# A change to a kernel

A Trainium2 kernel in raw Bass. Each change is traced through the code before it is run; then its result is given, and at the end why.

## The inputs

From the reference program:

~~~python
D_MODEL = 1024
BATCH = 1
SEQ = 512
DEPTH = 2
DEC_BATCH = 8
DEC_SEQ = 1
PAST_LEN = 4096
PAGE_SIZE = 128
N_EVEN = (DEPTH + 1) // 2
N_ODD = DEPTH // 2
CHUNK = 64
CONV_W = 4
EPS = 1e-6
DN_HEADS = 4
DN_DK = 128
DN_DV = 128
DN_QK = DN_HEADS * DN_DK
DN_V = DN_HEADS * DN_DV
DN_CONV_DIM = 2 * DN_QK + DN_V
SSM_HEADS = 8
SSM_P = 64
SSM_INNER = SSM_HEADS * SSM_P
SSM_GROUPS = 2
SSM_N = 128
SSM_CONV_DIM = SSM_INNER + 2 * SSM_GROUPS * SSM_N
MIX_EVEN = DN_V + SSM_INNER
IN_EVEN = DN_CONV_DIM + 2 * DN_HEADS + DN_V + SSM_INNER + SSM_CONV_DIM + SSM_HEADS
GLA_HEADS = 4
GLA_DK = 128
GLA_DV = 256
GLA_K = GLA_HEADS * GLA_DK
GLA_V = GLA_HEADS * GLA_DV
GLA_LR = 16
GLA_NORMALIZER = 16.0
IN_ODD = 2 * GLA_K + 2 * GLA_V + GLA_LR
PEER_HEADS = 8
PEER_DQ = 256
PEER_NKEYS = 128
PEER_TOPK = 16
PEER_N = PEER_NKEYS * PEER_NKEYS
PEER_BLOCK = 256
kernel_name = "hybrid_gdn_ssd_gla_peer_step"
~~~

The reference program's inputs, by name, type and shape:

~~~text
x_prompt: float32 [1, 512, 1024]
x_sample: float32 [8, 1, 1024]
state_dn_conv: float32 [1, 8, 3, 1536]
state_dn: float32 [1, 8, 4, 128, 128]
state_ssm_conv: float32 [1, 8, 3, 1024]
state_ssm: float32 [1, 8, 8, 64, 128]
state_gla: float32 [1, 8, 4, 128, 256]
ln_mix: float32 [2, 1024]
ln_ffn: float32 [2, 1024]
ln_final: float32 [1024]
w_in_even: float32 [1, 1024, 3600]
w_out_even: float32 [1, 1024, 1024]
dn_conv_w: float32 [1, 4, 1536]
dn_a_log: float32 [1, 4]
dn_dt_bias: float32 [1, 4]
dn_norm_w: float32 [1, 128]
ssm_conv_w: float32 [1, 4, 1024]
ssm_conv_b: float32 [1, 1024]
ssm_a_log: float32 [1, 8]
ssm_dt_bias: float32 [1, 8]
ssm_d: float32 [1, 8]
ssm_norm_w: float32 [1, 512]
w_in_odd: float32 [1, 1024, 3088]
gla_w_gate2: float32 [1, 16, 512]
gla_b_gate: float32 [1, 512]
gla_norm_w: float32 [1, 256]
w_out_odd: float32 [1, 1024, 1024]
peer_w_q: float32 [2, 1024, 2048]
peer_keys1: float32 [2, 8, 128, 128]
peer_keys2: float32 [2, 8, 128, 128]
peer_u: float32 [2, 16384, 1024]
peer_v: float32 [2, 16384, 1024]
~~~

## The kernel

This version passes the check below. Parts that the changes do not touch are left out, as marked.

~~~python
import concourse.bass as bass
from concourse import mybir
from contextlib import ExitStack
P = 128
D = 1024
KD = D // P
NP_TOK = 512
NS_TOK = 8
T = 520
EPS = 1e-6
NKEY = 128
TOPK = 16
PH = 8
NEXP = NKEY * NKEY
NPICK = PH * TOPK
RING = 7
SMALL = 8
DIAGS = 4
WSLOTS = 3
STEPS = 138
LEVELS = 7
GC = 32
BIG = 1e30
IDENT, ONES, CAUSAL, STRICT, LEVEL0 = 0, 1, 2, 3, 4
GLAMASK = LEVEL0 + LEVELS
NMASK = GLAMASK + 1
NLOADS = 11
GEMMS = [("even_in", 28), ("even_out", 8), ("query0", 16), ("odd_in", 24), ("odd_out", 8), ("query1", 16)]
BLOCKS = dict(GEMMS)
BASE = {name: sum(b for _, b in GEMMS[:k]) for k, (name, _) in enumerate(GEMMS)}
NBLOCKS = sum(BLOCKS.values())
S = 4
PAIR_AT = (0, 256)
PAIR_N = (256, 264)
MAXN = 264
TILE_AT = (0, 128, 256, 384, 512)
ROWS = (P, P, P, P, NS_TOK)
ORDER = [(name, p) for names in (("even_in", "even_out", "query0"), ("odd_in", "odd_out", "query1"))
         for p in range(2) for name in names]
FIRST_BLOCK = {k: sum(BLOCKS[n] for n, _ in ORDER[:i]) for i, k in enumerate(ORDER)}
UNITS = [(L, t) for L in range(2) for t in (0, 1, S, 2, 3)]
COUNT = [NS_TOK if t == S else NPICK for _, t in UNITS]
FIRST = [sum(COUNT[:u]) for u in range(len(UNITS) + 1)]
HSLOT = (0, 1, 0, 1, 2)
BEFORE = {u: [v for v in range(u) if HSLOT[UNITS[v][1]] == HSLOT[UNITS[u][1]]][-1:] for u in range(len(UNITS))}
END = 1 << 30
EVEN_B, ODD_A, ODD_B = 0, 259, 521
RATE = 6
TOPK_AT = [(-1, 1, -1), (0, 5, 127), (209, 6, 255), (237, 6, 263), (264, 5, 391),
           (423, 3, 519), (521, 5, 647), (723, 6, 775), (751, 6, 783), (785, 3, 911)]
def even_slot(p, off):
    return min(EVEN_B + off, FIRST[2] - 1) if p else -1
def odd_slot(p, off):
    return min(ODD_B + off, FIRST[7] - 1) if p else min(ODD_A + off, FIRST[5] - 1)
def topk_slot(u, off):
    at, _, limit = TOPK_AT[u]
    return -1 if u == 0 else min(at + off, limit)
def step_off(u, i):
    return 5 + i // TOPK_AT[u][1]
def done_off(j):
    return (KD * j + KD - 1) // RATE
E_NORM, E_IN, E_GATE, E_L2, E_SCAN, E_SCAN_LEN = 0, 8, 46, 52, 56, 37
E_SAMPLE, E_MIX, E_OUT, E_QUERY = 130, 162, 169, 186
O_NORM, O_IN, O_GK, O_SCAN, O_SCAN_LEN = 0, 13, 46, 54, 18
O_SAMPLE = 90
O_MIX, O_OUT, O_QUERY = (91, 130), (99, 138), (116, 155)
class Strand:
    def __init__(self, work):
        self.work = work
        self.slot = next(work, END)
    def upto(self, now):
        while self.slot <= now:
            self.slot = next(self.work, END)
def build_program(nc, io):
    f32, u32 = mybir.dt.float32, mybir.dt.uint32
    ALU = mybir.AluOpType
    ACT = mybir.ActivationFunctionType
    X = mybir.AxisListType.X
    with ExitStack() as ctx:
        def sb(name, shape, dt=f32):
            return ctx.enter_context(nc.sbuf_tensor(name, shape, dt))
        sems = {}
        def sem(name):
            if name not in sems:
                sems[name] = ctx.enter_context(nc.semaphore(name))
            return sems[name]
        xT = sb("xT", [P, KD, T])
        wring = sb("wring", [P, WSLOTS, KD, P])
        masks = sb("masks", [P, NMASK, P])
        ln = sb("ln", [P, 5, KD])
        iota = sb("iota", [P, TOPK])
        oneh = sb("oneh", [P, NS_TOK * NS_TOK])
        eps = sb("eps", [P, 4])
        conv_w = sb("conv_w", [P, 20, 4])
        conv_b = sb("conv_b", [P, 20])
        small_w = sb("small_w", [P, KD, 16])
        glr_w = sb("glr_w", [P, KD, 16])
        small_b = sb("small_b", [P, 16])
        a_log = sb("a_log", [P, 12])
        head_w = sb("head_w", [P, 16])
        gate2 = sb("gate2", [17, 512])
        ps = ctx.enter_context(nc.psum_tensor("ps", [P, 8, 512], f32))
        ident = masks[:, IDENT, :]
        ones = masks[:, ONES, :]
        causal = masks[:, CAUSAL, :]
        def mask4(k):
            return masks[:, k:k + 1, :].to_broadcast([P, 4, P])
        def bank4(bank):
            return ps[:, bank, :].rearrange("p (h i) -> p h i", h=4)
        ring = sb("ring", [P, RING, 2 * D])
        htok = sb("htok", [P, 3, D])
        otok = sb("otok", [P, D])
        diag = sb("diag", [P, DIAGS, P])
        picked = sb("picked", [P, 2, NPICK], u32)
        gates = sb("gates", [P, 2, NPICK])
        ids = sb("ids", [P, 2, NPICK])
        tail_gate = sb("tail_gate", [P, NS_TOK])
        tail_pick = sb("tail_pick", [P, NS_TOK], u32)
        pre = sb("pre", [P, SMALL])
        act_v = sb("act_v", [P, SMALL])
        gated = sb("gated", [P, SMALL])
        hT = sb("hT", [P, KD, MAXN])
        state = sb("state", [P, 1024])
        s_dn = state[:, 0:512].rearrange("p (h c) -> p h c", h=4)
        s_ssm = state[:, 512:1024]
        s_gla = state[:, :].rearrange("p (h c) -> p h c", h=4)
        KEEP = 8912
        keep = sb("keep", [P, KEEP])
        SCRATCH = 11400
        scratch = sb("scratch", [P, SCRATCH])
        class Region:
            def __init__(self, of, size, at=0):
                self.of, self.at, self.end = of, at, size
            def take(self, *shape, dt=f32):
                n = 1
                for x in shape:
                    n *= x
                v = self.of[:, self.at:self.at + n]
                self.at += n
                assert self.at <= self.end, (self.at, self.end)
                if dt != f32:
                    v = v.bitcast(dt)
                if len(shape) == 2:
                    v = v.rearrange("p (a b) -> p a b", a=shape[0])
                if len(shape) == 3:
                    v = v.rearrange("p (a b c) -> p a b c", a=shape[0], b=shape[1])
                return v
        ev = Region(keep, KEEP)
        conv = ev.take(20, MAXN)
        gz = ev.take(8, MAXN)
        hist = ev.take(20, 3)
        tail_c = ev.take(3, 20)
        g_raw = ev.take(5, 16)
        g_abs = ev.take(5, 16)
        g_sp = ev.take(5, 16)
        g12 = ev.take(5, 12)
        beta = ev.take(5, 4)
        neg_a = ev.take(12)
        norm_at = ev.at
        stage = ev.take(2, MAXN + 3)
        x_new = ev.take(20, NS_TOK)
        sc = Region(scratch, SCRATCH)
        dec = sc.take(12, P)
        erow = sc.take(12, P)
        (nmat, qkt, kbt, kout, vb, pmat, xmat, vt, qi, xd, xo) = [sc.take(4, P) for _ in range(11)]
        kb, wt, vn = vt, vt, xmat
        nl = sc.take(4, 512)
        btk = sc.take(2, P)
        eend = sc.take(12)
        gct = sc.take(12)
        egc = sc.take(12)
        b_e = sc.take(4)
        xd8, xo8 = [v.rearrange("p b (a c) -> p (b a) c", a=2) for v in (xd, xo)]
        cv = Region(scratch, SCRATCH)
        buf_c = cv.take(3, 20, NS_TOK)
        new_c = cv.take(3, 20, NS_TOK)
# ... lines 177 to 227 left out
        FINAL = ((0, 256, 7, 792), (256, 128, 9, 916), (384, 136, 10, END - 1))
        def norm_no(k, p):
            return 8 + p if k == 4 else 4 * (k // 2) + 2 * p + k % 2
        def norm_cols(k, p):
            return FINAL[p][0:2] if k == 4 else (PAIR_AT[p], PAIR_N[p])
        def norm_slot(k, p):
            if k == 4:
                return lambda off: FINAL[p][3] + off if p < 2 else END - 1
            if k < 2:
                base = E_NORM if k == 0 else E_OUT
                return lambda off: even_slot(p, base + off)
            base = O_NORM if k == 2 else O_OUT[p]
            return lambda off: odd_slot(p, base + off)
        def square_off(k, c):
            return c if k % 2 == 0 else done_off(c) + 1
        def even_scan(n):
            return lambda off: even_slot(n // 2, E_SCAN + E_SCAN_LEN * (n % 2) + off)
        def odd_scan(n):
            return lambda off: odd_slot(n // 2, O_SCAN + O_SCAN_LEN * (n % 2) + off)
        block = ctx.enter_context(nc.Block())
        @block.sync
        def _(sp):
            n = 0
            for dst, src in ((masks[:, :, :], io["masks"]), (xT[:, :, :], io["xT"]), (ln[:, :, :], io["ln"]),
                             (conv_w[:, :, :], io["conv_w"]), (conv_b[:, :], io["conv_b"]),
                             (small_w[:, :, :], io["small_w"]), (glr_w[:, :, :], io["glr_w"]),
                             (head_w[:, :], io["head_w"]), (gate2[:, :], io["gate2"]),
                             (small_b[:, :], io["small_b"].to_broadcast([P, 16])),
                             (a_log[:, :], io["a_log"].to_broadcast([P, 12]))):
                sp.dma_start(dst, src).then_inc(sem("params"), 16)
                n += 1
            assert n == NLOADS
# ... lines 260 to 267 left out
        def _(pool):
            LAG = RING
            def even(p):
                def at(off):
                    return even_slot(p, off + LAG)
# ... lines 273 to 309 left out
                def at(off):
                    return odd_slot(p, off + LAG)
# ... lines 312 to 333 left out
            def mixers():
                for layer in (even, odd):
                    for p in range(2):
                        yield from layer(p)
                for p in range(3):
                    yield norm_slot(4, p)(20 + LAG)
                    pool.wait_ge(sem("h_ready"), norm_no(4, p) + 1)
                    c0, n = norm_cols(4, p)
                    pool.dma_start(io["o_y"][:, :, c0:c0 + n], y_out[p]).then_inc(sem("y_stored"), 16)
# ... lines 343 to 345 left out
            front.upto(-1)
            for u, (L, t) in enumerate(UNITS):
                if t == S:
                    pool.wait_ge(sem("tail_chosen"), L + 1)
                else:
                    pool.wait_ge(sem("chosen"), u + 1)
                for k in range(COUNT[u]):
                    g = FIRST[u] + k
                    index = tail_pick[:, k:k + 1] if t == S else picked[:, HSLOT[t], k:k + 1]
                    if g >= RING:
                        pool.wait_ge(sem("v_done"), g - RING + 1)
                    pool.indirect_dma_start(
                        out=ring[:, g % RING, :], out_offset=None, in_=io["uv"][L],
# ... lines 359 to 368 left out
        def _(pe):
            def mm(out, lhsT, rhs, start=True, stop=True):
                return pe.matmul(out, lhsT, rhs, start=start, stop=stop)
            def norm(k, p):
                n = norm_cols(k, p)[1]
                yield norm_slot(k, p)(square_off(k, KD - 1) + 1)
                pe.wait_ge(sem("squares_added"), (norm_no(k, p) + 1) * KD)
                mm(ps[:, 2, 0:n], ones, nacc[:, 0:n]).then_inc(sem("ssq_ready"), 1)
# ... lines 377 to 392 left out
            def scan_even(n):
                slot = even_scan(n)
                at = 128 * (n % 2)
                def col(b):
                    return conv[:, b, at:at + P]
# ... lines 398 to 408 left out
                for h in range(4):
                    last = mm(ps[:, 6, h * P:(h + 1) * P], beta[:, n, h:h + 1].to_broadcast([P, P]), ident)
                last.then_inc(sem("rows_ready"), 1)
                yield slot(6)
# ... lines 413 to 422 left out
                for h in range(4):
                    last = pe.transpose(ps[:, 3, h * P:(h + 1) * P], col(4 + h), ident)
                last.then_inc(sem("kk_ready"), 1)
                yield slot(9)
                pe.wait_ge(sem("p0_ready"), n + 1)
                for h in range(4):
                    last = pe.transpose(ps[:, 7, h * P:(h + 1) * P], pmat[:, h, :], ident)
                last.then_inc(sem("x0_ready"), 1)
                yield slot(10)
                for h in range(4):
                    last = pe.transpose(ps[:, 4, h * P:(h + 1) * P], col(8 + h), ident)
                last.then_inc(sem("kk_ready"), 1)
                for l in range(1, LEVELS):
# ... lines 436 to 448 left out
                    if l == 2:
                        for j in range(2):
                            mm(ps[:, 5, j * P:(j + 1) * P], col(16 + j), col(18 + j))
                        for j in range(2):
                            pe.transpose(ps[:, 5, 256 + j * P:256 + (j + 1) * P], col(16 + j), ident)
                    if l == 3:
                        for b in range(4):
                            last = pe.transpose(ps[:, 6, b * P:(b + 1) * P], col(12 + b), ident)
                        last.then_inc(sem("ssm_mm"), 1)
                    if l < LEVELS - 1:
# ... lines 459 to 495 left out
            ROW_BANK = (2, 3, 6, 7)
            def sample_even():
                def slot(off):
                    return even_slot(1, E_SAMPLE + off)
# ... lines 500 to 514 left out
                for b in range(NS_TOK):
# ... lines 516 to 518 left out
                    for h in range(4):
                        last = mm(ps[:, ROW_BANK[b % 4], h * P:(h + 1) * P], sm_r[:, h, b:b + 1].to_broadcast([P, P]), ident)
                    last.then_inc(sem("delta_rows"), 1)
                yield slot(16)
# ... lines 523 to 529 left out
                for b in range(NS_TOK):
# ... lines 531 to 533 left out
                    for k in range(4):
                        last = mm(ps[:, ROW_BANK[b % 4], k * P:(k + 1) * P], sm_xd[:, k, b:b + 1].to_broadcast([P, P]), ident)
                    last.then_inc(sem("x_rows"), 1)
                yield slot(29)
# ... lines 538 to 586 left out
            def scan_odd(n):
# ... lines 588 to 596 left out
                for b in range(8):
                    if b % 4 == 0:
                        yield slot(1 + b // 4)
                    last = pe.transpose(ps[:, 3 + b // 4, (b % 4) * P:(b % 4 + 1) * P], oproj[:, 8 + b, at:at + P], ident)
                last.then_inc(sem("v_mm"), 1)
                yield slot(3)
# ... lines 603 to 606 left out
                for h in range(4):
                    last = pe.transpose(ps[:, 6, h * P:(h + 1) * P], kc[:, h, :], ident)
                last.then_inc(sem("gatt_mm"), 1)
                yield slot(5)
# ... lines 611 to 631 left out
            def sample_odd():
                def slot(off):
                    return odd_slot(1, O_SAMPLE + off)
# ... lines 635 to 637 left out
                for q in range(4):
                    if q:
                        pe.wait_ge(sem("gla_states_new"), q)
                    for b in range(2):
                        for h in range(4):
                            if h % 2 == 0:
                                yield slot(1 + 9 * q + 2 * b + h // 2)
                            for k in range(2):
                                o = (h * 2 + k) * P
                                last = mm(ps[:, 2 + 2 * b + o // 512, o % 512:o % 512 + P],
                                          oproj[:, 8 + 2 * h + k, 256 + 2 * q + b:256 + 2 * q + b + 1].to_broadcast([P, P]),
                                          ident)
                    last.then_inc(sem("gla_rows"), 1)
                    yield slot(8 + 9 * q)
# ... lines 652 to 693 left out
            def mixers():
                pe.wait_ge(sem("params"), 16 * NLOADS)
                for layer in (even, odd):
                    for p in range(2):
                        yield from layer(p)
                for p in range(3):
                    yield from norm(4, p)
            def choice():
                for u, (L, t) in enumerate(UNITS):
                    rows, p = ROWS[t], t >= 2
                    at = TILE_AT[t] - PAIR_AT[p]
                    yield topk_slot(u, 0)
                    pe.wait_ge(sem("keys_loaded"), 16 * (2 * L + p + 1))
                    name = f"query{L}"
                    pe.wait_ge(sem("gemm_free"), FIRST_BLOCK[name, int(p)] + BLOCKS[name])
                    if u:
                        pe.wait_ge(sem("htok_ready"), u)
                    if t == 3:
                        pe.wait_ge(sem("dotted"), FIRST[u - 1])
                    for k in range(2 * PH):
                        if k % 4 == 0:
                            yield topk_slot(u, k // 4)
                        last = mm(ps[0:rows, 4 + k // 4, (k % 4) * P:(k % 4 + 1) * P], query[:, k, at:at + rows], keys[:, k, :])
                    last.then_inc(sem("score_mm"), 1)
                    yield topk_slot(u, 5)
                    pe.wait_ge(sem("score_ready"), u + 1)
                    for c in range(KD):
                        last = pe.transpose(ps[0:rows, 4 + c // 4, (c % 4) * P:(c % 4 + 1) * P], hT[:, c, at:at + rows], ident)
                    last.then_inc(sem("htok_mm"), 1)
                    if t == S:
                        yield topk_slot(u, step_off(u, STEPS - 1))
                        pe.wait_ge(sem("chosen"), u + 1)
                        pe.wait_ge(sem("htok_ready"), u + 1)
                        for side in range(2):
                            last = pe.transpose(ps[:, 7, side * NS_TOK:(side + 1) * NS_TOK], ids[0:NS_TOK, side, :],
                                                ident[0:NS_TOK, 0:NS_TOK])
                        last.then_inc(sem("tail_mm"), 1)
            def spread(L, b):
                if b >= 2:
                    pe.wait_ge(sem("dotted"), FIRST[5 * L + 2] + b - 1)
                for h in range(2):
                    last = mm(ps[:, 4 + 2 * (b % 2) + h, :], ident[0:NS_TOK, b:b + 1].to_broadcast([NS_TOK, P]),
                              htok[0:NS_TOK, 2, 512 * h:512 * h + 512])
                last.then_inc(sem("spread"), 1)
            front, choose = Strand(mixers()), Strand(choice())
            front.upto(-1)
            choose.upto(-1)
            for u, (L, t) in enumerate(UNITS):
                if t == S:
                    pe.wait_ge(sem("tail_chosen"), L + 1)
# ... lines 744 to 746 left out
                if u:
                    pe.wait_ge(sem("added"), u)
                for k in range(COUNT[u]):
                    g = FIRST[u] + k
                    pe.wait_ge(sem("weighed"), g + 1)
                    for h in range(2):
                        if t == S:
                            out, weight = ps[0:NS_TOK, h, :], diag[:, g % DIAGS, 0:NS_TOK]
                        else:
                            out, weight = ps[:, h, :], diag[:, g % DIAGS, :]
                        last = mm(out, weight, ring[:, g % RING, D + 512 * h:D + 512 * h + 512], k == 0, k == COUNT[u] - 1)
                    last.then_inc(sem("v_done"), 1)
                    if t == S and k + 2 < NS_TOK:
                        spread(L, k + 2)
# ... lines 761 to 764 left out
                for c in range(KD):
                    out = ps[:, 0, c * rows:(c + 1) * rows] if t == S else ps[:, c // 4, (c % 4) * P:(c % 4 + 1) * P]
                    last = pe.transpose(out, otok[0:rows, c * P:(c + 1) * P], ident[0:rows, 0:rows])
                last.then_inc(sem("out_mm"), 1)
            front.upto(END - 1)
        @block.scalar
        def _(act):
            def f(out, in_, func, **k):
                return act.activation(out, in_, func, **k)
            def square(k, p, c):
                c0, n = norm_cols(k, p)
                q = norm_no(k, p)
                if k == 4:
                    act.wait_ge(sem("added"), FINAL[p][2])
                elif k % 2:
                    act.wait_ge(sem("gemm_free"), FIRST_BLOCK[("even_out", "odd_out")[k // 2], p] + c + 1)
                elif k:
                    act.wait_ge(sem("added"), (2, 5)[p])
                if q * KD + c > 1:
                    act.wait_ge(sem("squares_added"), q * KD + c - 1)
                f(nsq[:, c % 2, 0:n], xT[:, c, c0:c0 + n], ACT.Square).then_inc(sem("squares_ready"), 1)
            def root(k, p):
                n = norm_cols(k, p)[1]
                act.wait_ge(sem("ssq_ready"), norm_no(k, p) + 1)
                f(nrt[:, 0:n], ps[:, 2, 0:n], ACT.Sqrt, scale=1.0 / D, bias=eps[:, 0:1]).then_inc(sem("root_ready"), 1)
            def norm(k, p):
                slot = norm_slot(k, p)
                for c in range(KD):
                    yield slot(square_off(k, c))
                    square(k, p, c)
                yield slot(square_off(k, KD - 1) + 2)
                root(k, p)
            def copy(name, p, j, dst):
                b = FIRST_BLOCK[name, p] + j
                act.wait_ge(sem("gemm_done"), b + 1)
                f(dst, ps[:, 2 + b % 2, 0:PAIR_N[p]], ACT.Copy).then_inc(sem("gemm_free"), 1)
            def query_copies(L, p, slot, off):
                for j in range(2 * PH):
                    yield slot(p, off + done_off(j) + 1)
                    if p and j == 0:
                        for name, count in ((("even_stored", 64),), (("gla_chunk_stored0", 32), ("gla_chunk_stored1", 32)))[L]:
                            act.wait_ge(sem(name), count)
                    copy(f"query{L}", p, j, query[:, j, 0:PAIR_N[p]])
            def roots(count, out, in_, scale, e):
                act.wait_ge(sem("sums_ready"), count)
                f(out, in_, ACT.Sqrt, scale=scale, bias=eps[:, e:e + 1]).then_inc(sem("roots_ready"), 1)
            def scan_even(n):
                slot = even_scan(n)
# ... lines 813 to 817 left out
                for l in range(1, LEVELS):
                    yield slot(12 + 3 * (l - 1))
                    act.wait_ge(sem("vt_mm"), 6 * n + l)
                    f(vt, bank4(2), ACT.Copy).then_inc(sem("vt_ready"), 1)
                yield slot(29)
                act.wait_ge(sem("wt_mm"), n + 1)
                f(wt, bank4(7), ACT.Copy, scale=-1.0).then_inc(sem("wt_ready"), 1)
                yield slot(30)
                act.wait_ge(sem("vn_mm"), n + 1)
                f(vn, bank4(2), ACT.Copy).then_inc(sem("vn_ready"), 1)
            def even(p):
                n = PAIR_N[p]
# ... lines 830 to 862 left out
                act.wait_ge(sem("gates_abs"), p + 1)
                f(g_abs[:, r], g_abs[:, r], ACT.Exp, scale=-1.0).then_inc(sem("gates_exp"), 1)
                if p == 0:
                    f(neg_a, a_log[:, :], ACT.Exp)
# ... lines 867 to 888 left out
            def scan_odd(n):
                slot = odd_scan(n)
                yield slot(1)
                act.wait_ge(sem("dm_ready"), n + 1)
                f(e_q, dm, ACT.Exp)
                f(e_k, dm, ACT.Exp, scale=-1.0)
                f(e_b, bt, ACT.Exp)
                f(dl, dl, ACT.Exp).then_inc(sem("exps_ready"), 1)
                yield slot(3)
                act.wait_ge(sem("v_mm"), n + 1)
                f(vtok, ps[:, 3:5, :].rearrange("p b (v i) -> p (b v) i", v=4), ACT.Copy).then_inc(sem("vtok_ready"), 1)
            def odd(p):
                n = PAIR_N[p]
# ... lines 902 to 907 left out
                act.wait_ge(sem("glr_ones"), p + 1)
                f(glrT[0:16, 0:n], ps[0:16, 4, 0:n], ACT.Copy).then_inc(sem("glr_ready"), 1)
                yield odd_slot(p, O_GK + 4)
                act.wait_ge(sem("gk_abs"), p + 1)
                f(gk2, gk2, ACT.Exp, scale=-1.0).then_inc(sem("act_gk"), 1)
                if p:
                    f(sm_a2, sm_a2, ACT.Exp, scale=-1.0).then_inc(sem("act_gk"), 1)
                act.wait_ge(sem("act_gk"), (1, 4)[p])
                f(gk2, gk2, ACT.Ln, bias=eps[:, 2:3]).then_inc(sem("act_gk"), 1)
                if p:
                    f(sm_a2, sm_a2, ACT.Ln, bias=eps[:, 2:3]).then_inc(sem("act_gk"), 1)
                    yield odd_slot(p, O_GK + 5)
                    act.wait_ge(sem("sm_gk"), 1)
                    f(sm_a, sm_a, ACT.Exp, scale=1.0 / 16).then_inc(sem("sm_alpha"), 1)
                for i in range(2):
                    yield from scan_odd(2 * p + i)
                    if i == 0:
                        yield odd_scan(2 * p)(8)
                        act.wait_ge(sem("gemm_free"), FIRST_BLOCK["odd_in", p] + 24)
                        f(oproj[:, 16:24, 0:n], oproj[:, 16:24, 0:n], ACT.Silu).then_inc(sem("gz_ready"), 1)
                yield odd_slot(p, O_MIX[p])
                act.wait_ge(sem("mixed"), 3 + p)
                if p:
                    act.wait_ge(sem("gla_chunk_stored0"), 32)
                    act.wait_ge(sem("gla_chunk_stored1"), 32)
                f(o_sq[:, :, 0:n], hT[:, :, 0:n], ACT.Square).then_inc(sem("sq_ready"), 1)
                yield odd_slot(p, O_MIX[p] + 2)
                roots(9 + p, o_r[:, :, 0:n], ps[:, 4:8, 0:n], 1.0 / 256, 0)
                yield from norm(3, p)
                yield from query_copies(1, p, odd_slot, O_QUERY[p])
            def mixers():
                act.wait_ge(sem("params"), 16 * NLOADS)
                act.wait_ge(sem("eps_ready"), 1)
                for layer in (even, odd):
                    for p in range(2):
                        yield from layer(p)
                for p in range(3):
                    yield from norm(4, p)
            def choice():
                for u, (L, t) in enumerate(UNITS):
                    rows = ROWS[t]
                    yield topk_slot(u, 4)
                    act.wait_ge(sem("score_mm"), u + 1)
                    if u:
                        act.wait_ge(sem("chosen"), u)
                    f(score[0:rows].rearrange("p (b k) i -> p b (k i)", b=4), ps[0:rows, 4:8, :], ACT.Copy)\
                        .then_inc(sem("score_ready"), 1)
                    yield topk_slot(u, 6)
                    act.wait_ge(sem("htok_mm"), u + 1)
                    for v in BEFORE[u]:
                        act.wait_ge(sem("dotted"), FIRST[v + 1])
                    f(htok[0:rows, HSLOT[t], :].rearrange("p (b i) -> p b i", b=2), ps[0:rows, 4:6, :], ACT.Copy)\
                        .then_inc(sem("htok_ready"), 1)
                    yield topk_slot(u, step_off(u, 122))
                    act.wait_ge(sem("best_diff"), u + 1)
                    f(diff[0:rows], diff[0:rows], ACT.Exp).then_inc(sem("best_exp"), 1)
            front, choose = Strand(mixers()), Strand(choice())
            front.upto(-1)
            choose.upto(-1)
            for u, (L, t) in enumerate(UNITS):
                for k in range(COUNT[u]):
                    g = FIRST[u] + k
                    s = g % SMALL
                    act.wait_ge(sem("dotted"), g + 1)
                    f(act_v[:, s:s + 1], pre[:, s:s + 1], ACT.Gelu_apprx_tanh).then_inc(sem("gelu_done"), 1)
                    act.wait_ge(sem("gelu_done"), g + 1)
                    gate = tail_gate[:, k:k + 1] if t == S else gates[:, HSLOT[t], k:k + 1]
                    f(gated[:, s:s + 1], act_v[:, s:s + 1], ACT.Copy, scale=gate).then_inc(sem("gated"), 1)
                    act.wait_ge(sem("gated"), g + 1)
                    if g >= DIAGS:
                        act.wait_ge(sem("v_done"), g - DIAGS + 1)
                    if t == S:
                        dst, src = diag[:, g % DIAGS, 0:NS_TOK], oneh[:, k * NS_TOK:(k + 1) * NS_TOK]
                    else:
                        dst, src = diag[:, g % DIAGS, :], ident
                    f(dst, src, ACT.Copy, scale=gated[:, s:s + 1]).then_inc(sem("weighed"), 1)
                    front.upto(g)
                    choose.upto(g)
                act.wait_ge(sem("v_done"), FIRST[u + 1])
                if u:
                    act.wait_ge(sem("out_mm"), u)
                rows = ROWS[t]
                f(otok[0:rows].rearrange("p (b i) -> p b i", b=2), ps[0:rows, 0:2, :], ACT.Copy).then_inc(sem("otok_ready"), 1)
            front.upto(END - 1)
        @block.vector
        def _(dve):
            tt, stt, tsc, cp = dve.tensor_tensor, dve.scalar_tensor_tensor, dve.tensor_scalar, dve.tensor_copy
            SUB, ADD, MUL = ALU.subtract, ALU.add, ALU.mult
            scale = float(P) ** -0.5
            def signal(name):
                dve.drain()
                dve.sem_inc(sem(name), 1)
            def bc(v, n):
                return v.rearrange("p (k a) -> p k a", a=1).to_broadcast([P, v.shape[1], n])
            def at_end(v):
                return v[:, :, P - 1:P]
            def add_square(k, p, c):
                n = norm_cols(k, p)[1]
                dve.drain()
                dve.wait_ge(sem("squares_ready"), norm_no(k, p) * KD + c + 1)
                if c == 0:
                    cp(nacc[:, 0:n], nsq[:, 0, 0:n]).then_inc(sem("squares_added"), 1)
                else:
                    tt(nacc[:, 0:n], nacc[:, 0:n], nsq[:, c % 2, 0:n], ADD).then_inc(sem("squares_added"), 1)
            def scale_rows(k, p):
                c0, n = norm_cols(k, p)
                slot = norm_slot(k, p)
                off = square_off(k, KD - 1) + 3
                yield slot(off)
                dve.wait_ge(sem("root_ready"), norm_no(k, p) + 1)
                if k == 0 and p or k == 2:
                    dve.wait_ge(sem("htok_mm"), (2, None, 5, 7)[k + p - (k == 0)] if k else 2)
                dve.reciprocal(nrt[:, 0:n], nrt[:, 0:n])
                dve.drain()
                out = y_out[p] if k == 4 else hT
                for c in range(KD):
                    if c == 4:
                        yield slot(off + 1)
                    last = stt(out[:, c, 0:n], xT[:, c, c0:c0 + n], ln[:, k, c:c + 1], nrt[:, 0:n], MUL, MUL)
                last.then_inc(sem("h_ready"), 1)
            def norm(k, p):
                slot = norm_slot(k, p)
                for c in range(KD):
                    yield slot(square_off(k, c) + 1)
                    add_square(k, p, c)
                yield from scale_rows(k, p)
            def residual(name, p, k):
                c0, n = PAIR_AT[p], PAIR_N[p]
                slot = norm_slot(k, p)
                for j in range(KD):
                    yield slot(done_off(j) + 1)
# ... lines 1039 to 1047 left out
            def conv_block(p, j):
# ... lines 1049 to 1056 left out
                else:
                    cp(hist[:, j, :], x[:, 256:259])
                tsc(y, x[:, 3:259], conv_w[:, j, 3:4], conv_b[:, j:j + 1], MUL, ADD)
                for s in range(1, 4):
                    dve.drain()
# ... lines 1062 to 1064 left out
                def wcol(k):
                    return conv_w[:, :, k:k + 1].to_broadcast([P, 20, NS_TOK])
# ... lines 1067 to 1077 left out
            def l2_scale(p, r):
                n = PAIR_N[p]
                for b in range(0, 4, 2):
                    yield even_slot(p, E_L2 + 2 + 2 * r + b // 2)
                    if b == 0:
                        dve.wait_ge(sem("roots_ready"), 4 * p + r + 1)
                    v = sq8[:, 4 * r + b:4 * r + b + 2, 0:n]
                    dve.reciprocal(v, v)
                    dve.drain()
                    x = conv[:, 4 * r + b:4 * r + b + 2, 0:n]
                    tt(x, x, v, MUL)
                signal("l2_done")
            def gates_even(p):
# ... lines 1091 to 1100 left out
                stt(g_abs[:, r], g_raw[:, r], -1.0, g_raw[:, r], MUL, ALU.max)
                tsc(g_sp[:, r], g_raw[:, r], 0.0, None, ALU.max)
                signal("gates_abs")
            def gates_even_end(p):
                count = 2 + p
                r = slice(2 * p, 2 * p + count)
                dve.wait_ge(sem("gates_act"), p + 1)
                tt(g_sp[:, r], g_sp[:, r], g_abs[:, r], ADD)
                if p == 0:
                    tsc(neg_a, neg_a, -1.0, None, MUL)
                dve.drain()
                tt(g12[:, r], g_sp[:, r, 0:12], neg_a.rearrange("p (a c) -> p a c", a=1).to_broadcast([P, count, 12]), MUL)
                signal("g_ready")
            def scan_even(n):
                slot = even_scan(n)
                at = 128 * (n % 2)
                def cols(a, b):
                    return conv[:, a:b, at:at + P]
# ... lines 1119 to 1124 left out
                dve.drain()
                tsc(dec, dec, 0.0, None, ALU.min).then_inc(sem("dec_ready"), 1)
                tt(kb, cols(4, 8), bank4(6), MUL).then_inc(sem("kb_ready"), 1)
                yield slot(6)
# ... lines 1129 to 1194 left out
            ROW_BANK = (2, 3, 6, 7)
            def sample_even():
                def slot(off):
                    return even_slot(1, E_SAMPLE + off)
                S_ = slice(256, 264)
# ... lines 1200 to 1204 left out
                tt(sm_diag[0:NS_TOK], sm_val[0:NS_TOK].rearrange("p (a c) -> p a c", a=1).to_broadcast([NS_TOK, NS_TOK, 24]),
                   ident[0:NS_TOK, 0:NS_TOK].rearrange("p (b a) -> p b a", a=1).to_broadcast([NS_TOK, NS_TOK, 24]), MUL)\
                    .then_inc(sem("sm_diag_ready"), 1)
                yield slot(2)
# ... lines 1209 to 1309 left out
            def gates_odd(p):
                yield odd_slot(p, O_GK + 3)
                dve.wait_ge(sem("gk_mm"), p + 1)
                g2 = ps[:, 5:7, :]
                tsc(gk, g2, 0.0, None, ALU.min)
                dve.drain()
                stt(gk2, gk, -2.0, g2, MUL, ADD)
                if p:
                    dve.wait_ge(sem("gk_sample_mm"), 1)
                    a2 = ps[:, 4, 0:32].rearrange("p (h b) -> p h b", h=4)
                    tsc(sm_a, a2, 0.0, None, ALU.min)
                    dve.drain()
                    stt(sm_a2, sm_a, -2.0, a2, MUL, ADD)
# ... lines 1323 to 1328 left out
                dve.drain()
                tsc(gk, gk, 1.0 / 16, None, MUL)
                if p == 0:
                    dve.wait_ge(sem("even_stored"), 64)
# ... lines 1333 to 1337 left out
            def chunks(v):
                return v.rearrange("p h (c i) -> p (h c) i", i=GC)
            def scan_odd(n):
# ... lines 1341 to 1351 left out
                dve.wait_ge(sem("exps_ready"), n + 1)
                stt(qt, q, scale, e_q, MUL, MUL)
                tt(kt, k, e_k, MUL)
                tt(kc, k, dl, MUL).then_inc(sem("qk_ready"), 1)
                stt(qb, q, scale, e_b, MUL, MUL)
                yield slot(5)
                dve.wait_ge(sem("gatt_mm"), n + 1)
                tsc(gatt, bank4(5), BIG, -BIG, ALU.min, ALU.max)
                cp(ko, bank4(6))
                dve.drain()
# ... lines 1362 to 1376 left out
            def sample_odd():
                def slot(off):
                    return odd_slot(1, O_SAMPLE + off)
                yield slot(0)
                tsc(sm_q, oproj[:, 0:4, 256:264], scale, None, MUL).then_inc(sem("sm_q_ready"), 1)
                dve.wait_ge(sem("sm_alpha"), 1)
                for q in range(4):
# ... lines 1384 to 1418 left out
            def odd(p):
                yield from norm(2, p)
                dve.memset(glrT[0:17, :], 1.0)
                signal("glr_ones")
                yield from gates_odd(p)
                for i in range(2):
                    yield from scan_odd(2 * p + i)
                if p:
                    yield from sample_odd()
                yield from mix_odd(p)
                yield from residual("odd_out", p, 3)
            def mixers():
                for c, v in enumerate((EPS, P * EPS, 1.0)):
                    dve.memset(eps[:, c:c + 1], v)
                dve.memset(g_raw, 0.0)
                dve.memset(oneh[:, :], 0.0)
                dve.drain()
                dve.memset(oneh[:, 0:NS_TOK * NS_TOK:NS_TOK + 1], 1.0)
                signal("eps_ready")
                dve.wait_ge(sem("params"), 16 * NLOADS)
                for layer in (even, odd):
                    for p in range(2):
                        yield from layer(p)
                for p in range(3):
                    yield from norm(4, p)
            def topk_step(u, i):
                L, t = UNITS[u]
                rows = ROWS[t]
                R = slice(0, rows)
                if i == 0:
                    dve.wait_ge(sem("score_ready"), u + 1)
                if i < 80:
                    part, k = divmod(i, 16)
                    src, vals, idx = score[R, k, :], topv[R, k, :], topi[R, k, :]
                elif 82 <= i < 122:
                    part, k = divmod(i - 82, 8)
                    src, vals, idx = cand[R, k, :], bests[R, k, :], bestj[R, k, :]
                else:
                    part, k = None, 0
                if k == 0:
                    dve.drain()
                if part == 0:
                    dve.max(vals[:, 0:8], src)
                elif part == 1:
                    dve.max_index(idx[:, 0:8], vals[:, 0:8], src)
                elif part == 2:
                    dve.match_replace(out=src, in_to_replace=vals[:, 0:8], in_values=src, imm_value=-3e38)
                elif part == 3:
                    dve.max(vals[:, 8:16], src)
                elif part == 4:
                    dve.max_index(idx[:, 8:16], vals[:, 8:16], src)
                elif i == 80:
                    cp(topf[R], topi[R])
# ... lines 1472 to 1479 left out
                elif i < 133:
                    side, j = divmod(i - 123, 5)
                    op, by = ((ALU.logical_shift_right, 4), (ALU.bitwise_and, 15))[side]
                    e4 = eq[R].rearrange("p h (k a) -> p h k a", a=TOPK)
                    if j == 0:
                        tsc(posu[R], bestj[R], by, None, op)
                    elif j == 1:
                        cp(posf[R], posu[R])
                    elif j == 2:
                        tt(eq[R].rearrange("p h (k a) -> p (h k) a", a=TOPK),
                           posf[R].rearrange("p h (k a) -> p (h k) a", a=1).to_broadcast([rows, NPICK, TOPK]),
                           iota[R].rearrange("p (k a) -> p k a", k=1).to_broadcast([rows, NPICK, TOPK]), ALU.is_equal)
                    elif j == 3:
                        of = topf[R].rearrange("p (h s) a -> p h s a", s=2)[:, :, side:side + 1, :]
                        tt(e4, e4, of.to_broadcast([rows, PH, TOPK, TOPK]), MUL)
                    else:
                        dve.reduce_sum(ids[R, side, :], eq[R].rearrange("p h (k a) -> p (h k) a", a=TOPK), axis=X)
                elif i == 133:
                    dst = ids[R, 0, :] if t == S else picked[R, HSLOT[t], :]
                    stt(dst, ids[R, 0, :], float(NKEY), ids[R, 1, :], MUL, ADD)
                elif i == 134:
                    dve.wait_ge(sem("best_exp"), u + 1)
                    dve.reduce_sum(ssum[R], diff[R], axis=X)
                elif i == 135:
                    dve.reciprocal(ssum[R], ssum[R])
                elif i == 136:
                    for v in BEFORE[u]:
                        if t != S:
                            dve.wait_ge(sem("weighed"), FIRST[v + 1])
                    dst = ids[R, 1, :] if t == S else gates[R, HSLOT[t], :]
                    tt(dst.rearrange("p (h k) -> p h k", h=PH), diff[R],
                       ssum[R].rearrange("p (h a) -> p h a", a=1).to_broadcast([rows, PH, TOPK]), MUL)
                elif i == 137:
                    dve.sem_inc(sem("chosen"), 1)
            def choice():
                for u, (L, t) in enumerate(UNITS):
                    if u == 0:
                        dve.wait_ge(sem("iota_ready"), 1)
                    for i in range(STEPS):
                        yield topk_slot(u, step_off(u, i))
                        topk_step(u, i)
                    if t == S:
                        yield topk_slot(u, step_off(u, STEPS - 1) + 1)
                        dve.wait_ge(sem("tail_mm"), L + 1)
                        for v in BEFORE[u]:
                            dve.wait_ge(sem("weighed"), FIRST[v + 1])
                        cp(tail_pick[:, :], ps[:, 7, 0:NS_TOK])
                        cp(tail_gate[:, :], ps[:, 7, NS_TOK:2 * NS_TOK])
                        signal("tail_chosen")
            def add_out(u):
                dve.wait_ge(sem("out_mm"), u + 1)
                t = UNITS[u][1]
                x = xT[:, :, TILE_AT[t]:TILE_AT[t] + ROWS[t]]
                if t == S:
                    y = ps[:, 0, 0:KD * NS_TOK].rearrange("p (c b) -> p c b", c=KD)
                else:
                    y = ps[:, 0:2, :].rearrange("p b (c i) -> p (b c) i", c=4)
                tt(x, x, y, ADD).then_inc(sem("added"), 1)
            front, choose = Strand(mixers()), Strand(choice())
            front.upto(-1)
            choose.upto(-1)
            for u, (L, t) in enumerate(UNITS):
                if t != S:
                    dve.wait_ge(sem("htok_ready"), u + 1)
                for k in range(COUNT[u]):
                    g = FIRST[u] + k
                    if t == S:
                        dve.wait_ge(sem("spread"), L * NS_TOK + k + 1)
                        h = ps[:, 4 + 2 * (k % 2):6 + 2 * (k % 2), :]
                    else:
                        h = htok[:, HSLOT[t], :]
                    dve.wait_ge(sem(f"uv_loaded{g % RING}"), 16 * (g // RING + 1))
                    x = ring[:, g % RING, 0:D]
                    if t == S:
                        x = x.rearrange("p (b i) -> p b i", b=2)
                    stt(x, x, 1.0, h, MUL, MUL, accum_out=pre[:, g % SMALL:g % SMALL + 1]).then_inc(sem("dotted"), 1)
                    if k == 1 and u:
                        add_out(u - 1)
                    front.upto(g)
                    choose.upto(g)
            add_out(len(UNITS) - 1)
            front.upto(END - 1)
INPUTS = dict(
    masks=(P, NMASK, P), xT=(P, KD, T), ln=(P, 5, KD), conv_w=(P, 20, 4), conv_b=(P, 20), small_w=(P, KD, 16),
    glr_w=(P, KD, 16), head_w=(P, 16), gate2=(17, 512), small_b=(1, 16), a_log=(1, 12),
    conv_buf=(P, 3, 20, NS_TOK), s_dn=(P, 32 * P), s_ssm=(P, NS_TOK * 512), s_gla=(P, 32 * 256),
    keys0=(P, 16, NKEY), keys1=(P, 16, NKEY), weights=(NBLOCKS, P, D),
    uv0=(NEXP, 2 * D), uv1=(NEXP, 2 * D))
OUTPUTS = dict(
    o_y=(P, KD, T), o_conv_p=(P, 3, 20), o_conv_s=(P, 3, 20, NS_TOK), o_dn=(P, 9, 512), o_ssm=(P, 9, 512),
    o_gla=(P, 9, 1024))
def constant_masks():
    import numpy as np
    r, c = np.arange(P)[:, None], np.arange(P)[None, :]
    m = [r == c, r == r + 0 * c, c >= r, c > r]
    for l in range(LEVELS):
        s = 1 << l
        m.append((r // (2 * s) == c // (2 * s)) & (r // s < c // s))
    m.append((r // GC == c // GC) & (c >= r))
    return np.ascontiguousarray(np.stack(m, axis=1).astype(np.float32))
def kernel(**inp):
    import numpy as np
    import concourse.bacc as bacc
    from concourse.bass_utils import run_bass_kernel_spmd
    A = {k: np.asarray(v) for k, v in inp.items()}
    f = np.ascontiguousarray
    def rows(w):
        return w.reshape(KD, P, -1).transpose(1, 0, 2)
    def blocks(w):
        return w.reshape(KD, P, -1, P).transpose(2, 1, 0, 3).reshape(-1, P, D)
    def cols(v):
        return v.reshape(-1, P).T
    we, wo = A["w_in_even"][0], A["w_in_odd"][0]
    qkv, a_in, b_in, gate, z, xbc, dt_in = np.split(we, [1536, 1540, 1544, 2056, 2568, 3592], axis=1)
    qk, v_in, glr, og = np.split(wo, [1024, 2048, 2064], axis=1)
    x = np.concatenate([A["x_prompt"][0], A["x_sample"][:, 0]], axis=0)
    zero = np.zeros
    keys = [np.stack([A["peer_keys1"][l], A["peer_keys2"][l]], axis=1).reshape(16, NKEY, P).transpose(2, 0, 1)
            for l in range(2)]
    conv_buf = np.concatenate([A["state_dn_conv"][0], A["state_ssm_conv"][0]], axis=2)
    ins = dict(
        masks=constant_masks(),
        xT=x.T.reshape(KD, P, T).transpose(1, 0, 2),
        ln=np.stack([A["ln_mix"][0], A["ln_ffn"][0], A["ln_mix"][1], A["ln_ffn"][1], A["ln_final"]])
        .reshape(5, KD, P).transpose(2, 0, 1),
        conv_w=np.concatenate([A["dn_conv_w"][0], A["ssm_conv_w"][0]], axis=1).reshape(4, 20, P).transpose(2, 1, 0),
        conv_b=np.concatenate([zero((12, P), np.float32), A["ssm_conv_b"][0].reshape(8, P)], axis=0).T,
        small_w=rows(np.concatenate([a_in, dt_in, b_in], axis=1)),
        glr_w=rows(glr),
        head_w=np.concatenate([cols(A["dn_norm_w"][0]), cols(A["ssm_norm_w"][0]),
                               cols(np.repeat(A["ssm_d"][0], 64)), cols(A["gla_norm_w"][0]),
                               cols(A["gla_b_gate"][0]), zero((P, 1), np.float32)], axis=1),
        gate2=np.concatenate([A["gla_w_gate2"][0], A["gla_b_gate"]], axis=0),
        small_b=np.concatenate([A["dn_dt_bias"][0], A["ssm_dt_bias"][0], zero(4, np.float32)])[None],
        a_log=np.concatenate([A["dn_a_log"][0], A["ssm_a_log"][0]])[None],
        conv_buf=conv_buf.reshape(NS_TOK, 3, 20, P).transpose(3, 1, 2, 0),
# ... lines 1616 to 1618 left out
        keys0=keys[0], keys1=keys[1],
        weights=np.concatenate([blocks(np.concatenate([qkv, xbc, gate, z], axis=1)), blocks(A["w_out_even"][0]),
                                blocks(A["peer_w_q"][0]), blocks(np.concatenate([qk, v_in, og], axis=1)),
                                blocks(A["w_out_odd"][0]), blocks(A["peer_w_q"][1])], axis=0),
# ... lines 1623 to 1628 left out
    io = {k: nc.dram_tensor("in_" + k, s, f32, kind="ExternalInput").ap() for k, s in INPUTS.items()}
    for k, s in INPUTS.items():
        assert ins[k].shape == s and ins[k].dtype == np.float32, (k, ins[k].shape, s)
    io.update({k: nc.dram_tensor("out_" + k, s, f32, kind="ExternalOutput").ap() for k, s in OUTPUTS.items()})
# ... lines 1633 to 1646 left out
~~~

## The check

Each version is built for the chip and then run in the instruction-level simulator with its race detector on. The run must end, and the outputs must be finite and agree with the reference within bounds. A version can fail by a data race, a semaphore race, a deadlock, NaN or inf, wrong values, a read of memory that it has not written, or a refusal by the build. The simulator fills memory that was never written with NaN and refuses most reads of bytes that still belong to an earlier tile.

## Change 1, to the kernel above

~~~diff
--- before.py
+++ after.py
@@ -118,7 +118,6 @@
         tail_pick = sb("tail_pick", [P, NS_TOK], u32)
         pre = sb("pre", [P, SMALL])
         act_v = sb("act_v", [P, SMALL])
-        gated = sb("gated", [P, SMALL])
         hT = sb("hT", [P, KD, MAXN])
         state = sb("state", [P, 1024])
         s_dn = state[:, 0:512].rearrange("p (h c) -> p h c", h=4)
@@ -970,17 +969,6 @@
                     s = g % SMALL
                     act.wait_ge(sem("dotted"), g + 1)
                     f(act_v[:, s:s + 1], pre[:, s:s + 1], ACT.Gelu_apprx_tanh).then_inc(sem("gelu_done"), 1)
-                    act.wait_ge(sem("gelu_done"), g + 1)
-                    gate = tail_gate[:, k:k + 1] if t == S else gates[:, HSLOT[t], k:k + 1]
-                    f(gated[:, s:s + 1], act_v[:, s:s + 1], ACT.Copy, scale=gate).then_inc(sem("gated"), 1)
-                    act.wait_ge(sem("gated"), g + 1)
-                    if g >= DIAGS:
-                        act.wait_ge(sem("v_done"), g - DIAGS + 1)
-                    if t == S:
-                        dst, src = diag[:, g % DIAGS, 0:NS_TOK], oneh[:, k * NS_TOK:(k + 1) * NS_TOK]
-                    else:
-                        dst, src = diag[:, g % DIAGS, :], ident
-                    f(dst, src, ACT.Copy, scale=gated[:, s:s + 1]).then_inc(sem("weighed"), 1)
                     front.upto(g)
                     choose.upto(g)
                 act.wait_ge(sem("v_done"), FIRST[u + 1])
@@ -1535,6 +1523,18 @@
                 else:
                     y = ps[:, 0:2, :].rearrange("p b (c i) -> p (b c) i", c=4)
                 tt(x, x, y, ADD).then_inc(sem("added"), 1)
+            def weigh(u, k):
+                t, g = UNITS[u][1], FIRST[u] + k
+                s = g % SMALL
+                dve.wait_ge(sem("gelu_done"), g + 1)
+                if g >= DIAGS:
+                    dve.wait_ge(sem("v_done"), g - DIAGS + 1)
+                if t == S:
+                    dst, src = diag[:, g % DIAGS, 0:NS_TOK], oneh[:, k * NS_TOK:(k + 1) * NS_TOK]
+                    gate = tail_gate[:, k:k + 1]
+                else:
+                    dst, src, gate = diag[:, g % DIAGS, :], ident, gates[:, HSLOT[t], k:k + 1]
+                tsc(dst, src, act_v[:, s:s + 1], gate, MUL, MUL).then_inc(sem("weighed"), 1)
             front, choose = Strand(mixers()), Strand(choice())
             front.upto(-1)
             choose.upto(-1)
@@ -1553,10 +1553,13 @@
                     if t == S:
                         x = x.rearrange("p (b i) -> p b i", b=2)
                     stt(x, x, 1.0, h, MUL, MUL, accum_out=pre[:, g % SMALL:g % SMALL + 1]).then_inc(sem("dotted"), 1)
+                    if k:
+                        weigh(u, k - 1)
                     if k == 1 and u:
                         add_out(u - 1)
                     front.upto(g)
                     choose.upto(g)
+                weigh(u, COUNT[u] - 1)
             add_out(len(UNITS) - 1)
             front.upto(END - 1)
 INPUTS = dict(
~~~

### Trace

1. Hunks in order.
 - Hunk 1 removes the SBUF tensor `gated` [P, 8].
 - Hunk 2 (scalar loop) removes the wait on `gelu_done`, the gate multiply, `gated`, the wait on `v_done` and the write of `diag` with its `weighed` increment. Gelu into `act_v` stays, followed by `front.upto(g)` and `choose.upto(g)`.
 - Hunk 3 adds `weigh(u, k)` on vector: it waits `gelu_done` g+1 and `v_done` g-3, reads `ident` or `oneh`, `act_v`, and `gates` or `tail_gate`, writes `diag[:, g % 4]`, and increments `weighed`.
 - Hunk 4 calls `weigh(u, k - 1)` after dot k and before the strands, and `weigh(u, COUNT[u] - 1)` after the unit's loop.

2. Removed name. `gated` is the tensor read only by the deleted lines. The semaphore `gated` was waited on only there too. No printed reader remains.

3. Operands of the new `tsc`. `diag`, `ident`, `oneh`, `act_v` and `gates` are fp32 in SBUF, all starting at partition 0. The Trainium skill lets the Vector engine take two [P, 1] scalars of one dtype. For t == S, `oneh[:, k*8:(k+1)*8]` is [P, 8] and matches `diag[:, g % 4, 0:8]`. The operands are legal. The product (gelu × gate) × one-hot has the same value as before.

4. Are the scalar operands complete when read? `act_v` comes from ScalarE, and `dve.wait_ge(sem("gelu_done"), g + 1)` covers it. `gates` is written at step 136 on the same engine, and step 137 has `part = None, k = 0`, so `dve.drain()` precedes `chosen`. `tail_gate` is followed by `signal("tail_chosen")`, which drains. Both reads see finished data.

5. Reuse of slots. `diag` slot g%4 is overwritten after `v_done` g-3, which counts matmul g-4 as done. Gelu g overwrites `act_v[g % 8]`, last read by weigh g-8. Gelu g waits `dotted` g+1, and dot g is queued behind weigh g-8, with weigh g-2 as the latest one ahead of it inside a unit (weigh g-1 at a unit's first pick). The Trainium skill describes VectorE's queue as strict FIFO, so the wait on `dotted` g+1, which the compute instruction dot g raises behind weigh g-8, closes this reuse.

6. Does a `weighed` wait on vector now come before vector's own increment? FIRST = 0, 128, 256, 264, 392, 520, 648, 776, 784, 912, 1040. Step 136 waits for weighed `FIRST[v + 1]`:
 - u=3, v=0: needs 128, at slot min(237+27, 263) = 263.
 - u=4, v=1: needs 256, at slot 264+32 or less.
 - u=5, v=3: needs 392, at 423+5+45 = 473.
 - u=6, v=4: needs 520, at 521+27 = 548.
 - u=8, v=5: needs 648, at min(751+27, 783) = 778.
 - u=9, v=6: needs 776, after 785.
 - u=7, v=2 (the tail copy): needs 264, at slot 751.
 Every needed weigh has been queued by then.

7. Unit boundary. At u=1, PE waits `added` 1 before its first matmul. Vector issues dot 128, dot 129, weigh(1, 0), then `add_out(0)`. `add_out(0)` needs `out_mm` 1, which follows v_done 128; weigh(0, 127) was queued after unit 0's loop. weigh(1, 0) waits for v_done 125 and for `gelu_done` 129, and ScalarE reaches that gelu only after its own wait on v_done 128. This boundary moves.

8. Sample unit. Dot k+2 needs spread k+2, which PE issues after matmul k. Matmul k needs weigh k, queued after dot k+1. The spread's wait, `dotted` FIRST+k+1, is met as well. For k=0: dot 1, weigh 0, matmul 0, spread 2, dot 2. No cycle here.

9. The strands. Before the change, `weighed` for g needed only dot g, which vector queued ahead of its own strand work of slot g. Now weigh g sits behind vector's strand work of slot g. PE has `pe.wait_ge(sem("weighed"), g + 1)` and the matmuls before its own strand work of slot g. The `upto` calls lie in the left-out lines 761 to 764, which follow the matmul and the spread. Question: does vector's slot-s work ever wait for PE's slot-s work?

10. Ordinary norm handoffs. PE's sum is at square_off+1, ScalarE's root at +2, vector's scale at +3. For k=0, p=1 that is slots 8, 9 and 10. Vector can pass slot 9 once it has queued weigh 8, so these are separated.

11. The extra wait in `scale_rows` is `dve.wait_ge(sem("htok_mm"), (2, None, 5, 7)[...] if k else 2)`.
 - k=0, p=1: needs 2 at slot 10. PE transposes unit 1's tile at topk_slot(1, 5) = 5, which is earlier.
 - k=2, p=0: the index is 2, so the value is 5. The slot is odd_slot(0, 0 + 7 + 3) = min(259+10, 519) = 269.
 - k=2, p=1: needs 7 at 521+10 = 531. Unit 6's transposes are at 521+5 = 526, which is earlier.

12. Where is `htok_mm` 5 raised? It is unit 4's increment, after `yield topk_slot(u, 5)`. `TOPK_AT[4]` = (264, 5, 391), so the slot is min(264+5, 391) = 269. That is the same slot as vector's wait.

13. Is either side shifted away from 269?
 - Vector's front strand: everything in `even(1)` is capped by `FIRST[2] - 1` = 255. The norm(2, 0) adds run at slots 260 to 267, then the scale at 269.
 - PE's choice strand: unit 3 is capped at 263, and unit 4's scores are at 264 to 267, then 269. A strand runs work only when `self.slot <= now`, so neither side runs before 269.

14. Trace of g=269, which is unit 3, k=5 (FIRST[3] = 264).
 - Vector: dot 269, weigh(3, 4) for g=268, then `front.upto(269)`, which stops at `wait_ge(htok_mm, 5)` with htok_mm at 4. weigh(3, 5) for g=269 is queued only in iteration k=6, behind this wait.
 - PE: after iteration 268, it stands at `wait_ge(weighed, 270)` with weighed at 269. Unit 4's transposes come after it.
 - ScalarE has done gelu 269, but it no longer raises `weighed`.
 Vector waits for PE and PE waits for vector. In the old order ScalarE raised weighed 270 from dot 269 alone, so PE went on to the transposes.

15. Remaining places. Same-slot waits may also exist in left-out lines such as gemm and scan_even. They could only make the stall earlier, and its kind would not change. The two-slot tail handoff (PE at 236, vector at 237; 750 and 751) is separate.

16. Weighing. Operands, values and reuse hold in steps 3 to 5. The cycle of step 14 depends on program order and fixed slot numbers, so every schedule meets it. The forecast is a hang no later than slot 269, with vector at `htok_mm` >= 5 and PE at `weighed` >= 270.

Verdict before the run: it deadlocks (chance of passing: 3 in 100).

### Result

The version deadlocked.

~~~text
DeadlockException: Deadlock detected!
simulate(): machine quiescent with 42 timeline(s) still parked — deadlock:
  core 0 I-12946: parked on SemWait { wait: SyncWait { sync_type: semaphore, id: 190, ant_name: Some("dotted"), wait_mode: sem_ge_imm, wait_value: Some(271), wait_reg: None }, receive_overhead_ns: 8 }
  core 0 I-1653: parked on SemWait { wait: SyncWait { sync_type: semaphore, id: 119, ant_name: Some("v_done"), wait_mode: sem_ge_imm, wait_value: Some(270), wait_reg: None }, receive_overhead_ns: 8 }
  core 0 I-18159: parked on SemWait { wait: SyncWait { sync_type: semaphore, id: 171, ant_name: Some("htok_mm"), wait_mode: sem_ge_imm, wait_value: Some(5), wait_reg: None }, receive_overhead_ns: 7 }
  core 0 I-275: parked on SemWait { wait: SyncWait { sync_type: semaphore, id: 104, ant_name: Some("gemm_done"), wait_mode: sem_ge_imm, wait_value: Some(105), wait_reg: None }, receive_overhead_ns: 0 }
  core 0 I-7802: parked on SemWait { wait: SyncWait { sync_type: semaphore, id: 172, ant_name: Some("weighed"), wait_mode: sem_ge_imm, wait_value: Some(270), wait_reg: None }, receive_overhead_ns: 29 }
[cut]
~~~

## Trying a fix

Step 14 found it: vector is parked on `htok_mm` 5, PE on `weighed` 270. The `dotted` 271 wait is ScalarE's gelu 270, and `v_done` 270 is pool's gather 276. Weigh 269 must precede vector's slot-269 strands; `add_out` goes first, because PE's matmul needs `added`.

~~~diff
--- before.py
+++ after.py
@@ -1554,11 +1554,9 @@
                         x = x.rearrange("p (b i) -> p b i", b=2)
                     stt(x, x, 1.0, h, MUL, MUL, accum_out=pre[:, g % SMALL:g % SMALL + 1]).then_inc(sem("dotted"), 1)
-                    if k:
-                        weigh(u, k - 1)
                     if k == 1 and u:
                         add_out(u - 1)
+                    weigh(u, k)
                     front.upto(g)
                     choose.upto(g)
-                weigh(u, COUNT[u] - 1)
             add_out(len(UNITS) - 1)
             front.upto(END - 1)
~~~

Raising `weighed` g+1 before vector's strands of slot g lets PE reach its own slot g, as before the change. The new order makes vector wait for gelu g, hence for ScalarE's strands up to g-1. A ScalarE wait on a later vector slot would therefore deadlock; the printed ones point to the same or an earlier slot, but left-out lines may differ. The count of weighs and the reuse distances of `diag` and `act_v` stay covered. Chance of passing: 84 in 100.

The patched version deadlocked.

~~~text
DeadlockException: Deadlock detected!
simulate(): machine quiescent with 7 timeline(s) still parked — deadlock:
  Core 0: PE waits for DVE, DVE waits for ACT, ACT waits for PE.
  Core 0: PE is stuck at I-5769 (EventSemaphore, just before kernel.py:370): h_ready (Sem109) is 2 and must be >= 3. DVE I-15731 (TensorScalarPtr, kernel.py:1014) would add 1, but comes 5 instructions after I-15726, where DVE is stuck; 8 more instructions would add to it.
  Core 0: DVE is stuck at I-15726 (EventSemaphore, just before kernel.py:1537): gelu_done (Sem221) is 11 and must be >= 12. ACT I-12164 (Activation, kernel.py:772) would add 1, but comes 1 instruction after I-12162, where ACT is stuck; 1028 more instructions would add to it.
[cut]
~~~

### A second try, on top of the first

The first cause was right, but its cure closed a second cycle. Norm (0, 1) has `norm_no` 2, and vector raises `h_ready` 3 with its second half, at slot 0 + 7 + 3 + 1 = 11. PE already waits for it; likely that is the `even_in` product from `E_IN` = 8. ScalarE stands in its slot-10 strand, likely at the copy due at 8 + `done_off(0)` + 1 = 10. Having done 11 gelus, it cannot do the twelfth, which `weigh(0, 11)` wants before vector's slot 11. Change 1's placement asks only for gelu 10 there, and it ran up to slot 269. A repair needs that placement back and the one same-slot wait separated. Scaling rows of norm (2, 0) one slot later puts it at 270, behind weigh 269, with `h_ready` at 271, still before `O_IN`, 259 + 13 = 272.

~~~diff
--- before.py
+++ after.py
@@ -1001,5 +1001,5 @@
                 c0, n = norm_cols(k, p)
                 slot = norm_slot(k, p)
-                off = square_off(k, KD - 1) + 3
+                off = square_off(k, KD - 1) + (4 if k == 2 and p == 0 else 3)
                 yield slot(off)
                 dve.wait_ge(sem("root_ready"), norm_no(k, p) + 1)
@@ -1554,9 +1554,11 @@
                         x = x.rearrange("p (b i) -> p b i", b=2)
                     stt(x, x, 1.0, h, MUL, MUL, accum_out=pre[:, g % SMALL:g % SMALL + 1]).then_inc(sem("dotted"), 1)
+                    if k:
+                        weigh(u, k - 1)
                     if k == 1 and u:
                         add_out(u - 1)
-                    weigh(u, k)
                     front.upto(g)
                     choose.upto(g)
+                weigh(u, COUNT[u] - 1)
             add_out(len(UNITS) - 1)
             front.upto(END - 1)
~~~

At iteration 270 vector queues weigh 269 before its strands, so PE reaches the transposes of slot 269 and `htok_mm` 5 arrives. Slots up to 268 keep the order that the first run passed. The risk is a further same-slot wait of vector on PE in the left-out odd-layer lines beyond 269, which the first deadlock would have hidden. The printed waits there, among them `htok_mm` 7 at 531 against 526, are separated. Chance of passing: 74 in 100.

The patched version passed the check.

The run confirms, in the simulator and not on a chip, that lag-one weighing passes once norm (2, 0) scales at 270. The patch cures the fault and keeps change 1 whole, giving up one slot before `O_IN`. The first cause's "must precede vector's slot-269 strands" is false: weigh 269 still follows them. The `even_in` product and ScalarE's slot-10 copy were guesses at left-out lines.

## Why change 1 failed

Program order and semaphore values decide both deadlocks. With weighing one dot late, PE cannot finish matmul s until vector has passed its strands of slot s. No vector wait in those strands may then need a PE increment of slot s or later. Before the change ScalarE raised `weighed` s + 1 from dot s, which vector queues ahead of its strands of slot s, and that protected the wait on `htok_mm`.

The first try showed a second rule. With weighing ahead of the strands, vector passes to slot s only after ScalarE's strands up to s - 1. Those may then not wait, directly or through PE, for anything that vector raises at slot s or later. `h_ready` broke this. Before the change vector waited only for gelus of earlier picks, among others through `uv_loaded` and its waits on `weighed`, so it could run a few dots past a waiting ScalarE.

A chip would hang as well, because an unsatisfiable set of waits is a hang cause the Trainium skill names under debugging hangs (not run).

The trace in hindsight. The forecast was right, by the real cause. Step 14 decided it, resting on steps 12 and 13.
One number is false. Step 6 says "u=6, v=4: needs 520, at 521+27 = 548", but `TOPK_AT[6]` has rate 5, so the offset is 5 + 136 // 5 = 32 and the slot is 553. Weigh 519 is queued long before either, so its conclusion stands.
Step 9 placed PE's `upto` calls in left-out lines; the parked pair agrees with that placement. Step 15 left same-slot waits in left-out lines open; the pass of the patched version shows that none stops it in the simulator. The deadlock of the first try came from its new order, not from change 1.

To carry over. When a signal moves onto an engine whose strand work runs before the delayed increment, list that engine's waits at each slot and check that every increment of the waiting engine that they need, directly or through a third engine, is reached at an earlier slot, not the same one. Before moving the increment ahead of the strand work instead, check that nothing it waits for depends, even through a third engine, on that strand work.
